# A change to a kernel

A Trainium2 kernel in raw Bass. Each change is traced through the code before it is run; then its result is given, and at the end why.

## The inputs

From the reference program:

~~~python
D_MODEL = 2048
BATCH = 1
SEQ = 256
DEPTH = 1
CHUNK = 64
H_A = 8
DK_A = 128
DV_A = 128
D_A = H_A * DK_A
H_B = 8
DH_B = 128
D_B = H_B * DH_B
N_PAST_CHUNKS = 8
BAND = N_PAST_CHUNKS + 1
REL_FUTURE = CHUNK - 1
REL_PAST = 2 * CHUNK - 1
N_REL = REL_FUTURE + REL_PAST + 1
D_FF = -(-8 * D_MODEL // (3 * 256)) * 256
N_IN = 4 * D_A + 3 * D_B + 2 * D_MODEL
EPS = 1e-6
HEAD_DIM = 128
MIX_WIDTH = D_MODEL
NSA_HEADS = MIX_WIDTH // 2 // HEAD_DIM
NSA_KV_GROUPS = 2
NSA_HPG = NSA_HEADS // NSA_KV_GROUPS
MOBA_HEADS = MIX_WIDTH // 2 // HEAD_DIM
CMP_LEN = 32
CMP_STRIDE = 16
CMP_HIDDEN = HEAD_DIM
SEL_LEN = 64
SEL_TOPK = 16
WINDOW = 512
MOBA_BLOCK = 256
MOBA_TOPK = 3
D_FF_2 = 4 * D_MODEL
ROPE_THETA = 10000.0
NSA_Q_CHUNK = 64
MOBA_Q_CHUNK = 16
NSA_Q_W = NSA_HEADS * HEAD_DIM
NSA_KV_W = NSA_KV_GROUPS * HEAD_DIM
NSA_GATE_W = 3 * NSA_HEADS
MOBA_W = MOBA_HEADS * HEAD_DIM
IN_WIDTHS = (NSA_Q_W,) + (NSA_KV_W,) * 6 + (NSA_GATE_W, MOBA_W, MOBA_W, MOBA_W)
def setup_inputs(seed=0):
    out = dict(first_inputs(seed))
    for name, value in second_inputs(seed + 1).items():
        if name != "x":
            out[name + "_2"] = value
    return out
def setup_inputs(seed=0):
    import zlib
    import numpy as np
    out = dict(_drawn_inputs(seed))
    spreads = {}
    factors = {'b_gate': 8.0,
     'norm_mix': 5.456,
     'norm_ffn': 15.317,
     'hgrn_lb_logits': 2.867,
     'hgrn_out_gain': 7.875,
     'q_gain': 8.0,
     'k_gain': 8.0,
     'rel_bias': 22.733,
     'b_ada_2': 12.529,
     'pre_norm_mix_2': 47.143,
     'post_norm_mix_2': 200.0,
     'cmp_k_pos_2': 64.0,
     'cmp_v_pos_2': 165.602,
     'pre_norm_ffn_2': 200.0,
     'post_norm_ffn_2': 200.0,
     'cmp_k_w1_2': 4.017,
     'cmp_k_w2_2': 4.114,
     'cmp_v_w1_2': 3.511,
     'cmp_v_w2_2': 2.873}
    for name, (base, spread) in spreads.items():
        noise = np.random.default_rng([zlib.crc32(name.encode()), seed]).standard_normal(out[name].shape)
        drawn = base * np.exp(spread * noise) if base else spread * noise
        out[name] = __import__('jax').numpy.asarray(drawn.astype(out[name].dtype))
    for name, factor in factors.items():
        out[name] = (out[name] * factor).astype(out[name].dtype)
    return out
~~~

## The kernel

This version passes the check below. Parts that the changes do not touch are left out, as marked.

~~~python
from contextlib import ExitStack
import numpy as np
import concourse.bass as bass
from concourse import mybir
F32 = mybir.dt.float32
F32R = mybir.dt.float32r
U8 = mybir.dt.uint8
ACT = mybir.ActivationFunctionType
ALU = mybir.AluOpType
AX = mybir.AxisListType
ds = bass.ds
P = 128
T = 256
TT = T // P
D = 2048
KT = D // P
# ... lines 17 to 27 left out
SCALE = float(P) ** -0.5
# ... lines 29 to 31 left out
KU = 2
GCOL = 512
# ... lines 34 to 83 left out
PHASES = {}
# ... lines 85 to 90 left out
        PHASES[name] = (v, g)
# ... lines 92 to 127 left out
def build(nc, A, out, scratch):
    with ExitStack() as ctx:
        def sb(name, shape, dt=F32):
            return ctx.enter_context(nc.sbuf_tensor(name, shape, dt))
        sems = {}
        def S(name):
            if name not in sems:
                sems[name] = ctx.enter_context(nc.semaphore(name))
            return sems[name]
# ... lines 137 to 139 left out
        hH = sb("hH", [P, KT, T], F32R)
        hL = sb("hL", [P, KT, T], F32R)
# ... lines 142 to 150 left out
        rs = sb("rs", [P, 6, TT])
# ... lines 152 to 157 left out
        mod = sb("mod", [P, 96])
        modA = sb("modA", [P, 4, KT])
# ... lines 160 to 163 left out
        acc = ctx.enter_context(nc.psum_tensor("acc", [P, 2, 2 * GCOL], F32))
        W = ctx.enter_context(nc.psum_tensor("W", [P, 4, 512], F32))
        Wf = W[:].rearrange("p a b -> p (a b)")
# ... lines 167 to 174 left out
        ident, ones, flip = C("ident"), C("ones"), C("flip")
# ... lines 176 to 192 left out
        sb3 = blk(10)[:, 0:3 * 384].rearrange("p (r n) -> p r n", r=3)
        pt2 = blk(11, 0.5)[:, 0:2 * 384].rearrange("p (r n) -> p r n", r=2)
        def tokens(ap):
# ... lines 196 to 201 stand in the diff
        act32 = blk(5)
        junk = blk(6).rearrange("p (c t n) -> p c t n", c=2, t=TT)
        O = tokens(blk(0, 2))
        OB = tokens(blk(8, 2))
        rowB = blk(7)
        h32 = tiles(blk(4, 2))
        turned = Wf[:, 0:2 * GCOL]
# ... lines 209 to 215 left out
        hidP = W[:, 3, 0:128].rearrange("p (k c) -> p k c", k=2)
# ... lines 217 to 223 left out
        turns = [blk(6)] * 5 + [blk(7)] * 4
        roped = [tokens(b[:, 0:1024]) for b in turns]
        swung = [tokens(b[:, 1024:2048]) for b in turns]
# ... lines 227 to 266 left out
        def _(sp):
# ... lines 268 to 281 left out
            def group(w, c0, units, k0=0):
                for u in range(units):
                    load(wv[w][:, k0 + u * KU:k0 + (u + 1) * KU, c0:c0 + GCOL])
# ... lines 285 to 295 left out
            sp.dma_start(col[:], A["cols"]).then_inc(S("cols_in"), 16)
# ... lines 297 to 374 left out
            def down(i):
# ... lines 376 to 391 left out
            for c in range(4):
                sp.wait_ge(S("x_done"), c + 1)
                sp.dma_start(cols(out.rearrange("(t p) n -> p t n", p=P), c), cols(X, c)).then_inc(S("stored"), 16)
            sp.wait_ge(S("stored"), 64)
        @block.gpsimd
        def _(pool):
            def gate_bias(n):
                src = bass.AP(A["b_gate"].tensor, n * GCOL, [[0, P], [1, GCOL]])
# ... lines 400 to 417 left out
            pool.wait_ge(S("att_s"), N_B)
            pool.dma_start(X, A["x"].rearrange("(t p) n -> p t n", p=P)).then_inc(S("x_again"), 16)
            pool.wait_ge(S("merged"), 4)
# ... lines 421 to 429 stand in the diff
            pl = Place()
            def hi():
                s, v = pl.u % NRAW, pl.v % NSPLIT
                act.wait_ge(landed[s], 16 * (pl.u // NRAW + 1) + pl.ou * (16 // NRAW))
                if pl.v >= NSPLIT:
                    act.wait_ge(S("w_used"), pl.v + pl.ov - NSPLIT + 1)
                act.activation(whi[:, v], raw[:, s], ACT.Copy).then_inc(S("w_hi"), 1)
                pl.u += 1
                pl.v += 1
                if pl.follows():
                    pl.past()
            def group(units=8, hooks={}, begin=0):
                for u in range(begin, units):
                    hi()
                    if u in hooks:
                        hooks[u]()
                pl.g += 1
            def full(g, v):
                act.wait_ge(S("w_used"), v)
                return acc[:, g % 2]
            def root_table():
                act.activation(unused[:], epsc, ACT.Sqrt)
            def token_square(k, c, src):
                if 4 * (k - 1) + c > 1:
                    act.wait_ge(S("nm_sq"), 4 * (k - 1) + c - 1)
                for t in range(TT):
                    ins = act.activation(junk[:, c % 2, t], cols(src, c)[:, t], ACT.Square, accum_out=ssq[:, c, t:t + 1])
                ins.then_inc(S("nm_sq"), 1)
            def root(k):
                act.wait_ge(S("nm_tot"), k)
                act.activation(rs[:, k], tot[:], ACT.Sqrt, bias=epsc, scale=1.0 / D).then_inc(S("nm_root"), 1)
# ... lines 461 to 477 stand in the diff
                    act.wait_ge(S(f"x_in{u // 2}"), 16)
                for j in (2 * u, 2 * u + 1):
                    ins = act.activation(hH[:, j], x0[:, j], ACT.Identity, scale=V("norm_mix", 1, j))
# ... lines 481 to 483 left out
            def first_norm():
# ... lines 485 to 489 left out
                act.activation(rs[:, 0], tot[:], ACT.Sqrt, bias=epsc, scale=1.0 / D).then_inc(S("nm_root"), 1)
# ... lines 491 to 494 left out
            def evac_sig(g, v, dst, sem):
                def run():
# ... lines 497 to 499 left out
                    for t in range(TT):
                        ins = act.activation(dst[:, t], a[:, t], ACT.Sigmoid, scale=rs[:, 0, t:t + 1])
# ... lines 502 to 513 left out
            def q_copy(i):
                def run():
                    act.wait_ge(S("fq_turn"), 2 + i + 1)
                    act.activation(half(qa, i), acc[:, i], ACT.Copy).then_inc(S("q_in"), 1)
# ... lines 518 to 554 left out
            def off_copy():
                act.wait_ge(S("lvl"), 9)
                act.activation(off, Wf[:, 0:H * P], ACT.Copy).then_inc(S("off_in"), 1)
            def head_square(k):
                def run():
                    src = (ob, qb, kb)[k]
                    if k == 0:
                        act.wait_ge(S("o_mm"), 1)
                        act.wait_ge(S("ext_out"), 16)
                        act.activation(ob, Wf, ACT.Copy).then_inc(S("o_in"), 1)
# ... lines 565 to 570 left out
            def head_root(k):
                def run():
                    act.wait_ge(S("hn_sum"), k + 1)
                    act.activation(rr[:, 0], rr[:, 2], ACT.Sqrt, bias=epsc, scale=1.0 / P).then_inc(S("hn_root"), 1)
# ... lines 575 to 580 left out
            def head_copy(k):
                def run():
                    x, g = ((qb, q_scale[:]), (kb, V("k_gain")))[k - 1]
                    act.wait_ge(S("hn_turn"), k + 1)
                    act.activation(x, Wf, ACT.Identity, scale=g).then_inc(S("hn_done"), 1)
# ... lines 586 to 597 left out
            def att(n, n0, n1):
# ... lines 599 to 603 left out
                if n0 <= n - 2 < n1:
# ... lines 605 to 609 left out
                    act.activation(pt2[:, m % 2, 0:width], W[:, 2, 0:width], ACT.Copy).then_inc(S("att_pt"), 1)
                if n0 <= n < n1:
                    kind = jobs[n][0]
                    act.wait_ge(S("att_neg"), n + 1)
                    for t, (a, b) in enumerate(parts(kind)):
                        p = sb3[:, n % 3, a:b]
                        ins = act.activation(p, p, ACT.Exp, bias=stat[:, 1, n % 3, t:t + 1],
                                             scale=1.0 if kind == "bias" else SCALE,
# ... lines 618 to 625 left out
            def yb_hi():
                act.wait_ge(S("w_used"), PHASES["gate_b"][0])
                act.wait_ge(S("att_y"), H)
                act.activation(yH[:], tiles(yb), ACT.Copy).then_inc(S("y_hi"), 1)
# ... lines 630 to 636 left out
            def merged_hi(c):
                act.wait_ge(S("w_used"), PHASES["proj_b"][0])
                act.wait_ge(S("m_turn"), c + 1)
                act.activation(hH[:, 4 * c:4 * c + 4], tiles(turned), ACT.Copy).then_inc(S("m_hi"), 1)
# ... lines 641 to 663 left out
            def evac_x1(c):
                def run():
                    act.wait_ge(S("h_turn"), c + 1)
                    if c == 0:
                        act.wait_ge(S("m_lo"), 4)
                    for m in range(4):
                        j = 4 * c + m
                        ins = act.activation(mT[:, j], turned[:, m * T:(m + 1) * T], ACT.Identity,
                                             scale=V("norm_ffn", 1, j))
                    ins.then_inc(S("h_ready"), 1)
                return run
            def hi_x1(c):
                def run():
                    act.wait_ge(S("w_used"), PHASES["out"][0] + 24 + 2 * c + 2)
# ... lines 678 to 701 left out
            def ffn1(begin, down, n):
                if down:
# ... lines 704 to 707 left out
                    act.activation(yH[:, 0:GT], tiles(turned), ACT.Copy).then_inc(S("ff_hi"), 1)
# ... lines 709 to 714 left out
                if not down:
# ... lines 716 to 719 left out
                if down:
                    for _ in range(8):
                        hi()
                pl.g += 6 if down else 2
# ... lines 724 to 727 left out
            pl.leave(10, 32, 24, 6, 1)
            act.wait_ge(S("ff_turn"), 11)
            act.activation(yH[:, GT:], tiles(turned), ACT.Copy).then_inc(S("ff_hi"), 1)
# ... lines 731 to 745 stand in the diff
                def run():
                    act.wait_ge(S("w_used"), v)
                    act.activation(dst, tokens(acc[:, g % 2])[:, :, T:], ACT.Copy).then_inc(S("kv_in"), 1)
                return run
            def headed(e, g, dst, width=1024):
                def run():
                    act.wait_ge(S("rope_turn"), e + 1)
                    act.activation(dst, acc[:, g % 2, 0:width], ACT.Copy).then_inc(S("headed"), 1)
                return run
            v2, gg = PHASES["cmp_kv"][0], PHASES["cmp_kv"][1]
# ... lines 756 to 758 left out
            def x_hi(kind):
                def run():
                    act.wait_ge(S("cx"), kind + 1)
                    src = cx[:, kind * 1024:kind * 1024 + 960].rearrange("p (l c) -> p l c", c=30)
                    act.activation(cxp[kind][:, :, 0], src, ACT.Copy).then_inc(S("cx_hi"), 1)
# ... lines 764 to 770 left out
            def gates_sig():
                act.wait_ge(S("gates_mm"), 1)
                act.activation(gateT, W[0:N_GATE, 2, 0:T], ACT.Sigmoid).then_inc(S("gates_sig"), 1)
# ... lines 774 to 777 left out
            def kvc_copy():
                act.wait_ge(S("cmp_kv"), 1)
# ... lines 780 to 819 left out
            act.activation(yH[:], tiles(on), ACT.Copy).then_inc(S("y_hi"), 1)
            pl.g += 1
            n = N_N
            gw, vw = PHASES["wo"][1], PHASES["wo"][0]
            def wo_copy(i):
                return evac_copy(gw + i, vw + 4 * (i + 1), cols(O, i), "wo_in", False)
# ... lines 826 to 839 left out
            act.activation(hH[:, 0:8], tiles(om), ACT.Copy).then_inc(S("om_hi"), 1)
            pl.g += 1
            def square_o(c):
                def run():
                    act.wait_ge(S("o_sum"), c + 1)
                    token_square(3, c, O)
                return run
            def row_copy(n):
                def run():
# ... lines 849 to 854 stand in the diff
            pl.phase("ffn2_first")
            hi()
# ... lines 857 to 871 stand in the diff
            def up(begin, n, prev):
                for u in range(begin, 4):
                    hi()
# ... lines 875 to 886 left out
                act.activation(gtmp, acc[:, pl.g % 2], ACT.Relu).then_inc(S("f2_relu"), 1)
# ... lines 888 to 890 left out
            def second(n, downs, last=False):
# ... lines 892 to 896 left out
                act.activation(gtmp, acc[:, (pl.g + 1) % 2], ACT.Relu).then_inc(S("f2_relu"), 1)
# ... lines 898 to 932 left out
        def _(pe):
# ... lines 934 to 937 left out
            def group(units, xh, xl, free, k0=0, ready=None, hooks={}):
                for name, value in free:
                    pe.wait_ge(S(name), value)
                a = acc[:, pl.g % 2]
                for u in range(units):
                    if ready:
                        ready(u)
                    v = pl.v % NSPLIT
                    def products(x, w, start, stop):
                        for k in range(KU):
                            kt = k0 + u * KU + k
                            first = start and u == 0 and k == 0
                            last = stop and u == units - 1 and k == KU - 1
                            wt = w[:, v, k * GCOL:(k + 1) * GCOL]
                            for t in range(TT):
                                ins = mm(a[:, t * GCOL:(t + 1) * GCOL], x[:, kt, t * P:(t + 1) * P], wt, first, last)
                        return ins
                    pe.wait_ge(S("w_hi"), pl.v + pl.ov + 1)
                    products(xh, whi, True, False)
                    products(xl, whi, False, False)
                    pe.wait_ge(S("unit_done"), pl.u + pl.ou + 1)
                    products(xh, wlo, False, True).then_inc(S("w_used"), 1)
                    pl.u += 1
                    pl.v += 1
                    if pl.follows() and pl.past():
                        ada_sum()
                    if u in hooks:
                        hooks[u]()
                pl.g += 1
            def ada_sum():
# ... lines 968 to 973 left out
                for m in range(GT):
                    o = modP[:, ds((a + pl.oa) * GT + m, 1)] if pl.looping else modP[:, a * GT + m:a * GT + m + 1]
                    ins = mm(o, adaacc[:, m * P:(m + 1) * P], one, True, True)
# ... lines 977 to 984 stand in the diff
                    for t in range(TT):
                        ins = pe.transpose(ps[:, m * T + t * P:m * T + (t + 1) * P], src[:, t, m * P:(m + 1) * P], ident)
                ins.then_inc(S(sem), 1)
            def spread(n, a):
                if n % 2:
                    pe.wait_ge(S("row_in"), n)
                else:
                    pe.wait_ge(S("row_cols"), n // 2 + 1)
                for j in range(8):
# ... lines 994 to 1006 stand in the diff
                        pe.wait_ge(S("f_in"), 2)
                        pe.wait_ge(S("q_in"), 2)
                        pe.wait_ge(S("mod_in"), 1)
# ... lines 1010 to 1013 left out
                    if l < 8:
                        for j in range(2 * H):
                            c = slice(j * P, (j + 1) * P)
# ... lines 1017 to 1023 left out
            def hgrn_out():
                pe.wait_ge(S("off_in"), 1)
                pe.wait_ge(S("i_in"), 2)
                for h in range(H):
                    c = slice(h * P, (h + 1) * P)
# ... lines 1029 to 1133 left out
            def y_ready(index):
                def run(u):
                    if u == 0:
                        pe.wait_ge(S("y_lo"), index)
# ... lines 1138 to 1157 left out
            def turn_x1(c):
# ... lines 1159 to 1161 left out
                if c:
                    pe.wait_ge(S("h_ready"), c)
                turn(cols(X, c), turned, "h_turn")
            pl.phase("out")
            for i in range(4):
                hooks = {3: lambda: turn_x1(i - 1)} if i else {1: turn_merged(3)}
                group(8, hH, hL, (("pb_in", 3 + i) if i < 2 else ("x1", i - 1),), ready=merged_ready, hooks=hooks)
            def turn_act(n):
                pe.wait_ge(S("ff_act"), n)
                turn(tokens(act32[:, 0:1024]), turned, "ff_turn")
            def ffn1(n, free, down, hooks={}):
                pl.phase("ffn1" if down else "ffn1_first")
                group(8, hH, hL, free[0:1], ready=None if down else h_ready(1), hooks=hooks)
                group(8, hH, hL, free[1:2])
                if down:
                    down1(n, (("ff_g", n + 1), ("ff_act", n + 1)))
            def down1(n, free, last=False):
                pe.wait_ge(S("ff_lo"), n)
                for g in range(4):
                    if g == 2 and not last:
                        turn_act(n + 1)
                    group(2, yH, yL, free[g:g + 1] if g < 2 else (("ff_sum", (n - 1) * 4 + g - 1),),
                          k0=GT if last else 0)
            ffn1(0, (("x1", 3), ("x1", 4)), False, hooks={1: lambda: turn_x1(3)})
            ffn1(1, (("ff_g", 1), ("ff_act", 1)), True, hooks={1: lambda: turn_act(1)})
            with pe.Fori(0, 9) as i:
                pl.enter(i, 32, 24, 6, 1)
# ... lines 1189 to 1195 stand in the diff
                    for m in range(heads):
                        for t in range(TT):
                            ins = pe.transpose(acc[:, g % 2, m * T + t * P:m * T + (t + 1) * P],
                                               roped[e][:, t, m * P:(m + 1) * P], ident)
# ... lines 1200 to 1206 stand in the diff
            def cmp_unit(kind, u):
                def run():
                    if u == 0:
                        pe.wait_ge(S("cx_lo"), kind + 1)
                    pe.wait_ge(S("unit_done"), pl.u + 1)
                    for k in range(8):
                        c, x = slice(k * P, (k + 1) * P), cxp[kind][:, u * 8 + k]
# ... lines 1214 to 1220 left out
            def gates_mm():
                pe.wait_ge(S("wg_lo"), 1)
                pe.wait_ge(S("mod_in"), 2)
                for k in range(KT):
                    o = W[0:N_GATE, 2, 0:T]
                    mm(o, wgh[:, k], hH[:, k], k == 0, False)
                    mm(o, wgh[:, k], hL[:, k], False, False)
                    ins = mm(o, wgl[:, k], hH[:, k], False, k == KT - 1)
                ins.then_inc(S("gates_mm"), 1)
            def gates_turn():
                pe.wait_ge(S("gates_sig"), 1)
                for t in range(TT):
                    ins = pe.transpose(W[:, 2, t * N_GATE:(t + 1) * N_GATE], gateT[:, t * P:(t + 1) * P],
                                       ident[0:N_GATE, 0:N_GATE])
                ins.then_inc(S("gates_turn"), 1)
            def compressed():
# ... lines 1237 to 1240 left out
                ins.then_inc(S("cmp_kv"), 1)
# ... lines 1242 to 1249 left out
            for j in range(6):
# ... lines 1251 to 1262 left out
                elif j <= 4:
                    hooks[3] = rope_turn(4 + j, gg + 4 + j)
                group(8, hH, hL, frees[j], hooks=hooks)
# ... lines 1266 to 1268 left out
            for i, at in enumerate(((2, 3), (0, 2, 3), (0, 2, 3), (0, 2, 3))):
# ... lines 1270 to 1273 left out
                group(4, yH, yL, frees[i:i + 1], ready=y_ready(3), hooks=hooks)
# ... lines 1275 to 1277 left out
            def om_ready(u):
                if u == 0:
                    pe.wait_ge(S("om_lo"), 1)
# ... lines 1281 to 1287 stand in the diff
                    pe.wait_ge(S("f2_lo"), 2 * n - 1)
                turn(tokens(act32[:, h * 1024:(h + 1) * 1024]), turned, "f2_turn")
            def down2(n, free, hooks={}, last=False):
                pe.wait_ge(S("f2_lo"), 2 * n)
                for g in range(4):
                    group(4, hH if last else yH, hL if last else yL,
# ... lines 1294 to 1300 stand in the diff
                    hooks = {0: {2: lambda: turn_square(n + 1, 0)}, 1: {3: lambda: turn_square(n + 1, 1)}} if last else {}
                    down2(n, (("f2_relu", 2 * n + 1), ("f2_relu", 2 * n + 2)), hooks)
            ffn2(0, (("o_sum", 3), ("o_sum", 4)), False)
            ffn2(1, (("f2_relu", 1), ("f2_relu", 2)), True)
            with pe.Fori(0, 2) as i:
                pl.enter(i, 72, 64, 12, 1)
                for r in range(2):
                    ffn2(i * 2 + (r + 2), (("f2_sum", i * 8 + (4 * r + 3)), ("f2_sum", i * 8 + (4 * r + 4))), True)
            pl.leave(2, 72, 64, 12, 1)
            for n in (6, 7):
                ffn2(n, (("f2_sum", 4 * n - 5), ("f2_sum", 4 * n - 4)), True, last=n == 7)
            down2(8, (("f2_sum", 27), ("f2_sum", 28)), {0: {2: lambda: spread(2, 3)}, 1: {2: lambda: spread(3, 3)}}, last=True)
        @block.vector
        def _(dve):
# ... lines 1315 to 1320 left out
            def lo(n=1):
                for _ in range(n):
                    s, v = pl.u % NRAW, pl.v % NSPLIT
                    dve.wait_ge(S("w_hi"), pl.v + pl.ov + 1)
                    dve.tensor_tensor(wlo[:, v], raw[:, s], whi[:, v].bitcast(F32), ALU.subtract)\
                       .then_inc(S("unit_done"), 1)
                    pl.u += 1
                    pl.v += 1
                    if pl.follows():
                        ada_unit()
            def ada_unit():
                s = pl.u % NRAW
                dve.wait_ge(landed[s], 16 * (pl.u // NRAW + 1) + pl.ou * (16 // NRAW))
                for e in range(2):
# ... lines 1335 to 1339 left out
                    else:
# ... lines 1341 to 1344 left out
                        ins = dve.scalar_tensor_tensor(out=o, in0=w, scalar=c, in1=o, op0=ALU.mult, op1=ALU.add)
# ... lines 1346 to 1348 left out
            def modulation(n, c0, c1):
                dve.wait_ge(S("ada_sum"), n)
                dve.tensor_tensor(mod[:, c0:c1], modP[:, c0:c1], V("b_ada", c1 - c0, c0), ALU.add)\
# ... lines 1352 to 1354 left out
            def scaled(a, gain, scale, add):
                return dve.scalar_tensor_tensor(out=modA[:, a], in0=mod[:, scale:scale + 16], scalar=add,
                                                in1=V(gain, 16), op0=ALU.add, op1=ALU.mult)
            def group(units=8, hooks={}, begin=0):
                for u in range(begin, units):
                    lo()
                    if u in hooks:
                        hooks[u]()
                pl.g += 1
            def token_total(k):
                dve.wait_ge(S("nm_sq"), 4 * k)
                dve.tensor_reduce(tot[:], ssq[:].rearrange("p c t -> p t c"), AX.X, ALU.add).then_inc(S("nm_tot"), 1)
            def token_rstd(k):
                dve.wait_ge(S("nm_root"), k + 1)
                dve.reciprocal(rs[:, k], rs[:, k]).then_inc(S("rs_in"), 1)
                dve.wait_ge(S("rs_in"), k)
            def h_low(index, h32, c):
# ... lines 1372 to 1404 stand in the diff
                    ins = dve.scalar_tensor_tensor(out=hL[:, j], in0=x0[:, j], scalar=V("norm_mix", 1, j),
                                                   in1=hH[:, j].bitcast(F32), op0=ALU.mult, op1=ALU.subtract)
                ins.then_inc(S("x_lo"), 1)
# ... lines 1408 to 1419 left out
            dve.tensor_tensor(lb[:, 0], l0, lb[:, 2], ALU.subtract)
            dve.tensor_tensor(lb[:, 1], l1, lb[:, 2], ALU.subtract).then_inc(S("lb_step"), 1)
            def first_rstd():
                dve.wait_ge(S("nm_root"), 1)
                dve.reciprocal(rs[:, 0], rs[:, 0]).then_inc(S("rs0_in"), 1)
                dve.wait_ge(S("rs0_in"), 1)
            def bounds():
                then(dve.tensor_scalar(q_scale[:], V("q_gain"), SCALE, None, ALU.mult))
# ... lines 1428 to 1430 left out
                then(dve.tensor_tensor(lb[:, 4], lb[:, 0], lb[:, 3], ALU.mult))
                then(dve.tensor_scalar(lb[:, 5], lb[:, 4], -1.0, 1.0, ALU.mult, ALU.add))
# ... lines 1433 to 1476 left out
            def diff(l):
# ... lines 1478 to 1483 left out
                else:
                    v = bc.rearrange("p (h t s) -> p h t s", h=H, t=TT)[:, :, 0]
                    dve.tensor_tensor(Cb.rearrange("p (h t s) -> p h t s", h=H, t=TT)[:, :, 0], v,
                                      v[:, :, P - 1:P].to_broadcast([P, H, P]), ALU.subtract).then_inc(S("c_diff"), 1)
# ... lines 1488 to 1492 left out
            def decayed(l):
                def run():
# ... lines 1495 to 1498 left out
                    dve.tensor_tensor(v[:, :, 1], v[:, :, 1], qv[:, :, 1], ALU.mult).then_inc(S("c_done"), 1)
# ... lines 1500 to 1537 left out
            def y_low(n, src):
                dve.wait_ge(S("y_hi"), n)
                dve.tensor_tensor(yL[:], tiles(src), yH[:].bitcast(F32), ALU.subtract).then_inc(S("y_lo"), 1)
# ... lines 1541 to 1585 left out
                    dve.tensor_scalar(stat[:, 1, r], stat[:, 0, r], -1.0 if kind == "bias" else -SCALE, None, ALU.mult)\
# ... lines 1587 to 1589 left out
            def by_gate_a(i):
                def run():
                    m = cols(M, i)
                    dve.wait_ge(S("gate_in"), i + 1)
                    dve.wait_ge(S("w_used"), PHASES["proj_a"][0] + 4 * (i + 1))
                    dve.tensor_tensor(m, m, tokens(acc[:, (PHASES["proj_a"][1] + i) % 2]), ALU.mult).then_inc(S("pa_in"), 1)
                return run
            def by_gate_b(i):
                def run():
                    g, m = cols(sgb, i), cols(M, i)
                    dve.wait_ge(S("gate_in"), i + 5)
                    dve.wait_ge(S("w_used"), PHASES["proj_b"][0] + 4 * (i + 1))
                    dve.tensor_tensor(g, g, tokens(acc[:, (PHASES["proj_b"][1] + i) % 2]), ALU.mult).then_inc(S("pb_in"), 1)
# ... lines 1603 to 1615 left out
            def merged_low(c):
                q = slice(4 * c, 4 * c + 4)
                dve.wait_ge(S("m_hi"), c + 1)
                dve.tensor_tensor(hL[:, q], tiles(turned), hH[:, q].bitcast(F32), ALU.subtract).then_inc(S("m_lo"), 1)
# ... lines 1620 to 1623 left out
            def add_x(i):
                def run():
                    if i == 0:
                        dve.wait_ge(S("x_again"), 16)
                    dve.wait_ge(S("w_used"), PHASES["out"][0] + 8 * (i + 1))
                    x = cols(X, i)
                    dve.tensor_tensor(x, x, tokens(acc[:, (PHASES["out"][1] + i) % 2]), ALU.add).then_inc(S("x1"), 1)
# ... lines 1631 to 1657 left out
            def product_low(n, q=slice(0, GT)):
                dve.wait_ge(S("ff_hi"), n)
                dve.tensor_tensor(yL[:, q], tiles(turned), yH[:, q].bitcast(F32), ALU.subtract).then_inc(S("ff_lo"), 1)
            def add_down(g, n, v):
                dve.wait_ge(S("w_used"), v)
                dve.wait_ge(S("ff_sum"), (n - 1) * 4 + g) if not isinstance(n, int) or (n - 1) * 4 + g > 0 else None
                x = cols(X, g)
                dve.tensor_tensor(x, x, tokens(acc[:, (PHASES["ffn1"][1] + g) % 2]), ALU.add).then_inc(S("ff_sum"), 1)
            def ffn1(n, begin, before, down):
# ... lines 1667 to 1697 left out
                if down:
                    dve.wait_ge(S("ff_turn"), n)
                gated(tokens(act32[:, 0:1024]), acc[:, (PHASES["ffn1"][1] + 1) % 2], "ff_act")
                if down:
                    lo(2)
                    add_down(0, n, here() - 4)
                    lo(2)
                    add_down(1, n, here() - 4)
# ... lines 1706 to 1711 left out
            product_low(11, slice(GT, 2 * GT))
            lo(2)
            add_down(2, 10, pl.v - 4)
            lo(2)
            add_down(3, 10, pl.v - 4)
            lo(2)
            add_down(0, 11, pl.v - 4)
            lo(2)
            add_down(1, 11, pl.v - 4)
            modulation(15, 8, 60)
            scaled(0, "pre_mix", 16, 1.0)
# ... lines 1723 to 1732 stand in the diff
                def run():
                    dve.wait_ge(S("w_used"), v)
                    if e in (0, 3, 4):
                        dve.wait_ge(S("kv_in"), (0, 3, 4).index(e) + 1)
# ... lines 1737 to 1740 left out
                    a, r, w = h(tokens(acc[:, g % 2])), h(roped[e]), h(swung[e])
                    d = P // 2
                    dve.tensor_tensor(r, a, tab("cos"), ALU.mult)
                    dve.tensor_tensor(w[..., 0:d], a[..., d:P], tab("sin")[..., 0:d], ALU.mult)
                    then(dve.tensor_tensor(w[..., d:P], a[..., 0:d], tab("sin")[..., d:P], ALU.mult))
                    dve.tensor_tensor(r, r, w, ALU.add).then_inc(S("roped"), 1)
                return run
            def blocks(kind):
                def run():
                    dve.wait_ge(S("headed"), 1)
                    base = arena[:, 0:1]
                    src = bass.AP(base.tensor, base.offset + kind * 2 * T,
                                  [list(base.ap[0]), [1, CMP_LEN], [T, 2], [CMP_STRIDE, N_CMP]])
# ... lines 1754 to 1765 left out
            def hidden_sum():
                dve.wait_ge(S("w_used"), PHASES["selwin"][0] + 16)
# ... lines 1768 to 1814 left out
            dve.tensor_tensor(hL[:, 0:8], tiles(om), hH[:, 0:8].bitcast(F32), ALU.subtract).then_inc(S("om_lo"), 1)
            pl.g += 1
            def wo_add(i):
                def run():
                    dve.wait_ge(S("wo_in"), i + 1)
                    dve.wait_ge(S("w_used"), PHASES["wo"][0] + 16 + 4 * (i + 1))
                    o = cols(O, i)
                    dve.tensor_tensor(o, o, tokens(acc[:, (PHASES["wo"][1] + i) % 2]), ALU.add).then_inc(S("o_sum"), 1)
                return run
            def by_row(c, summed, rows):
                def run():
                    dve.wait_ge(S(summed[0]), summed[1] + c + 1)
                    dve.wait_ge(S("row_in"), rows + (1 if c < 2 else 2))
                    r = rowB[:, c * GCOL:(c + 1) * GCOL].unsqueeze(1).to_broadcast([P, TT, GCOL])
                    dve.tensor_tensor(cols(OB, c), cols(O, c), r, ALU.mult).then_inc(S("by_row"), 1)
                return run
            group(4, hooks={3: wo_add(0)})
# ... lines 1832 to 1841 stand in the diff
                token_total(k)
                token_rstd(k)
                dve.wait_ge(S("by_row"), rows)
                for c in range(4):
                    for t in range(TT):
                        x = cols(X, c)[:, t]
                        ins = dve.scalar_tensor_tensor(out=x, in0=cols(OB, c)[:, t], scalar=rs[:, k, t:t + 1], in1=x,
                                                       op0=ALU.mult, op1=ALU.add)
# ... lines 1850 to 1856 stand in the diff
                if not isinstance(n[1], int) or n[1] > 2:
                    dve.wait_ge(S("f2_turn"), n[1] - 2)
                o = act32[:, i * 1024:(i + 1) * 1024]
                dve.tensor_tensor(o, gtmp, gtmp, ALU.mult).then_inc(S("f2_act"), 1)
            def square_low(n, h, lo=yL, hi=yH):
                q = slice(4 * h, 4 * h + 4)
                dve.wait_ge(S("f2_hi"), 2 * n - 1 + h)
                dve.tensor_tensor(lo[:, q], tiles(turned), hi[:, q].bitcast(F32), ALU.subtract).then_inc(S("f2_lo"), 1)
            def add_down2(g, n, v):
# ... lines 1866 to 1870 left out
                o = cols(O, g)
                dve.tensor_tensor(o, o, tokens(acc[:, (PHASES["ffn2"][1] + g) % 2]), ALU.add).then_inc(S("f2_sum"), 1)
            def ffn2(n, begin, before, down, last=False):
                here = lambda: pl.v + pl.ov
                if down:
                    pl.phase("ffn2")
# ... lines 1877 to 1879 left out
                if down:
                    square_low(n, 0)
                lo(3)
                if down:
# ... lines 1884 to 1948 left out
~~~

## The check

Each version is built for the chip and then run in the instruction-level simulator with its race detector on. The run must end, and the outputs must be finite and agree with the reference within bounds. A version can fail by a data race, a semaphore race, a deadlock, NaN or inf, wrong values, a read of memory that it has not written, or a refusal by the build. The simulator fills memory that was never written with NaN and refuses most reads of bytes that still belong to an earlier tile.

## Change 1, to the kernel above

~~~diff
--- before.py
+++ after.py
@@ -196,6 +196,11 @@
             return ap.rearrange("p (t n) -> p t n", t=TT)
         def cols(ap, c):
             return ap[:, :, c * GCOL:(c + 1) * GCOL]
+        def ring(u, g):
+            b = W[:, u % 2] if u % 4 < 2 else acc[:, g % 2, u % 2 * GCOL:(u % 2 + 1) * GCOL]
+            return b.rearrange("p (k t) -> p k t", t=T)
+        def base(index):
+            return 4 if index == 2 else 12
         X = tokens(blk(2, 2))
         gtmp = blk(4, 0.5)
         gt2 = tokens(gtmp)
@@ -421,9 +426,9 @@
             pool.dma_start(wg, wv["w_in_2"][:, :, DA + 3 * GCOL:DA + 3 * GCOL + N_GATE]).then_inc(S("wg_in"), 16)
             pool.dma_start(w2[:, 0], A["cmp_k_w2_2"]).then_inc(S("wg_in"), 16)
             pool.dma_start(w2[:, 1], A["cmp_v_w2_2"]).then_inc(S("wg_in"), 16)
-            pool.wait_ge(S("h_lo"), 8)
+            pool.wait_ge(S("h_lo"), base(3))
             pool.memset(hid.rearrange("p k g c -> p (k g c)"), 0.0).then_inc(S("hid_zero"), 1)
-            pool.wait_ge(S("h_lo"), 12)
+            pool.wait_ge(S("h_lo"), base(3) + 8)
             pool.memset(blk(0, 2), 0.0).then_inc(S("o_zero"), 1)
         @block.scalar
         def _(act):
@@ -461,17 +466,11 @@
             def norm_hi(k, c, h32):
                 act.wait_ge(S("h_ready"), 4 * (k - 1) + c + 1)
                 act.activation(hH[:, 4 * c:4 * c + 4], h32[:, 4 * c:4 * c + 4], ACT.Copy).then_inc(S("h_hi"), 1)
-            def modulated(index, a, shift, odd):
-                for c in range(4):
-                    ps = odd if c % 2 else turned
-                    act.wait_ge(S("h_turn"), 4 * (index - 1) + c + 1)
-                    for m in (2, 3):
-                        j = 4 * c + m
-                        ins = act.activation(h32[:, j], ps[:, m * T:(m + 1) * T], ACT.Identity,
-                                             scale=modA[:, a, j:j + 1], bias=mod[:, shift + j:shift + j + 1])
-                    ins.then_inc(S("h_part"), 1)
-                    act.wait_ge(S("h_part"), 4 * (index - 2) + c + 1)
-                    norm_hi(index, c, h32)
+            def modulated(index):
+                for u in range(8):
+                    q = slice(KU * u, KU * (u + 1))
+                    act.wait_ge(S("h_mod"), 8 * (index - 2) + u + 1)
+                    act.activation(hH[:, q], h32[:, q], ACT.Copy).then_inc(S("h_hi"), 1)
             act.wait_ge(S("cols_in"), 16)
             for u in range(8):
                 if u % 2 == 0:
@@ -731,15 +730,15 @@
             for _ in range(8):
                 hi()
             pl.g += 4
-            for c, ahead in enumerate((0, 2, 2, 0)):
+            root_table()
+            for c, ahead in enumerate((0, 2, 1, 0)):
                 for _ in range(ahead):
                     hi()
-                if c == 3:
-                    root_table()
                 act.wait_ge(S("ff_sum"), 40 + c + 1)
                 token_square(2, c, X)
             root(2)
-            modulated(2, 0, 0, acc[:, (PHASES["cmp_kv"][1] + 1) % 2])
+            hi()
+            modulated(2)
             act.wait_ge(S("wg_in"), 48)
             act.activation(wgh[:], wg[:], ACT.Copy).then_inc(S("wg_hi"), 1)
             def values(g, v, dst):
@@ -849,6 +848,7 @@
                     act.wait_ge(S("row_mm"), n + 1)
                     act.activation(rowB[:, n % 2 * 1024:(n % 2 + 1) * 1024], turned, ACT.Copy).then_inc(S("row_in"), 1)
                 return run
+            root_table()
             group(4, hooks={3: row_copy(0)})
             group(4, hooks={1: square_o(0), 3: row_copy(1)})
             group(4, hooks={1: square_o(1)})
@@ -857,15 +857,14 @@
             hi()
             square_o(2)()
             hi()
-            hi()
-            root_table()
             square_o(3)()
             root(3)
             for c in range(4):
                 act.wait_ge(S("x_mix"), c + 1)
                 token_square(4, c, X)
             root(4)
-            modulated(3, 2, 48, acc[:, (PHASES["ffn2"][1] + 1) % 2])
+            hi()
+            modulated(3)
             def turned_hi(n, h, dst):
                 act.wait_ge(S("f2_turn"), 2 * n - 1 + h)
                 act.activation(dst[:, 4 * h:4 * h + 4], tiles(turned), ACT.Copy).then_inc(S("f2_hi"), 1)
@@ -977,8 +976,10 @@
                 ins.then_inc(S("ada_sum"), 1)
             def h_ready(index):
                 def run(u):
-                    if u % 2 == 0:
-                        pe.wait_ge(S("h_lo"), 4 * (index - 1) + u // 2 + 1)
+                    if index > 1:
+                        pe.wait_ge(S("h_lo"), base(index) + u + 1)
+                    elif u % 2 == 0:
+                        pe.wait_ge(S("h_lo"), u // 2 + 1)
                 return run
             def turn(src, ps, sem):
                 for m in range(GT):
@@ -994,13 +995,21 @@
                     w = modA[:, a, n % 2 * 8 + j:n % 2 * 8 + j + 1].to_broadcast([P, P])
                     ins = mm(turned[:, j * P:(j + 1) * P], w, ident, True, True)
                 ins.then_inc(S("row_mm"), 1)
-            def modulated(index, odd):
-                for c in range(4):
-                    pe.wait_ge(S("xn"), 4 * (index - 2) + c + 1)
-                    if c >= 2:
-                        pe.wait_ge(S("h_ready"), 4 * (index - 1) + c - 1)
-                        pe.wait_ge(S("h_part"), 4 * (index - 2) + c - 1)
-                    turn(cols(O, c), odd if c % 2 else turned, "h_turn")
+            def turn_unit(index, u, g):
+                pe.wait_ge(S("xn"), 8 * (index - 2) + u + 1)
+                if u >= 4:
+                    pe.wait_ge(S("h_mod"), 8 * (index - 2) + u - 3)
+                for k in range(KU):
+                    for t in range(TT):
+                        ins = pe.transpose(ring(u, g)[:, k, t * P:(t + 1) * P],
+                                           O[:, t, (KU * u + k) * P:(KU * u + k + 1) * P], ident)
+                ins.then_inc(S("h_turn"), 1)
+            def modulated(index, g):
+                for u in range(4):
+                    turn_unit(index, u, g)
+                def later(u):
+                    return lambda: turn_unit(index, u, g)
+                return {u: later(u + 4) for u in range(4)}
             def level(l):
                 def run():
                     if l == 0:
@@ -1189,7 +1198,7 @@
                 ffn1(i + 2, (("ff_sum", i * 4 + 3), ("ff_sum", i * 4 + 4)), True)
             pl.leave(9, 32, 24, 6, 1)
             down1(11, (("ff_sum", 39), ("ff_sum", 40)), last=True)
-            modulated(2, acc[:, (PHASES["cmp_kv"][1] + 1) % 2])
+            turns2 = modulated(2, PHASES["cmp_kv"][1] + 1)
             def rope_turn(e, g, heads=GT):
                 def run():
                     pe.wait_ge(S("roped"), e + 1)
@@ -1200,7 +1209,7 @@
                     ins.then_inc(S("rope_turn"), 1)
                 return run
             gg = PHASES["cmp_kv"][1]
-            group(8, hH, hL, (("ff_sum", 43),), ready=h_ready(2))
+            group(8, hH, hL, (("ff_sum", 43),), ready=h_ready(2), hooks=turns2)
             pl.phase("qn")
             group(8, hH, hL, (("ff_sum", 44),), hooks={2: rope_turn(0, gg)})
             group(8, hH, hL, (("headed", 1),), hooks={2: rope_turn(1, gg + 1)})
@@ -1281,7 +1290,7 @@
             for i in range(4):
                 hooks = {2: lambda: spread(i, 1)} if i < 2 else {}
                 group(4, hH, hL, frees[i:i + 1], ready=om_ready, hooks=hooks)
-            modulated(3, acc[:, (PHASES["ffn2"][1] + 1) % 2])
+            turns3 = modulated(3, PHASES["ffn2"][1] + 1)
             def turn_square(n, h):
                 pe.wait_ge(S("f2_act"), 2 * n - 1 + h)
                 if h:
@@ -1294,7 +1303,7 @@
                           free[g:g + 1] if g < 2 else (("f2_sum", (n - 1) * 4 + g - 1),), hooks=hooks.get(g, {}))
             def ffn2(n, free, down, last=False):
                 pl.phase("ffn2" if down else "ffn2_first")
-                turns = {1: lambda: turn_square(n, 0), 4: lambda: turn_square(n, 1)} if down else {}
+                turns = {1: lambda: turn_square(n, 0), 4: lambda: turn_square(n, 1)} if down else turns3
                 group(8, hH, hL, free[0:1], ready=None if down else h_ready(3), hooks=turns)
                 group(8, hH, hL, free[1:2])
                 if down:
@@ -1372,33 +1381,34 @@
                 dve.wait_ge(S("h_hi"), 4 * (index - 1) + c + 1)
                 q = slice(4 * c, 4 * c + 4)
                 dve.tensor_tensor(hL[:, q], h32[:, q], hH[:, q].bitcast(F32), ALU.subtract).then_inc(S("h_lo"), 1)
-            def modulated(k, index, a, shift, odd):
-                def scale(c):
+            def modulated(k, index, a, shift, g, between={}):
+                def scale(u):
+                    q = slice(KU * P * u, KU * P * (u + 1))
                     for t in range(TT):
-                        ins = dve.tensor_scalar(cols(O, c)[:, t], cols(X, c)[:, t], rs[:, k, t:t + 1], None, ALU.mult)
+                        ins = dve.tensor_scalar(O[:, t, q], X[:, t, q], rs[:, k, t:t + 1], None, ALU.mult)
                     ins.then_inc(S("xn"), 1)
-                def evac(c):
-                    dve.wait_ge(S("h_turn"), 4 * (index - 1) + c + 1)
-                    ps = odd if c % 2 else turned
-                    for m in (0, 1):
-                        j = 4 * c + m
-                        ins = dve.tensor_scalar(h32[:, j], ps[:, m * T:(m + 1) * T], modA[:, a, j:j + 1],
+                def evac(u):
+                    dve.wait_ge(S("h_turn"), base(index) + u + 1)
+                    for m in range(KU):
+                        j = KU * u + m
+                        ins = dve.tensor_scalar(h32[:, j], ring(u, g)[:, m], modA[:, a, j:j + 1],
                                                 mod[:, shift + j:shift + j + 1], ALU.mult, ALU.add)
-                    ins.then_inc(S("h_ready"), 1)
+                    ins.then_inc(S("h_mod"), 1)
+                def low(u):
+                    dve.wait_ge(S("h_hi"), base(index) + u + 1)
+                    q = slice(KU * u, KU * (u + 1))
+                    dve.tensor_tensor(hL[:, q], h32[:, q], hH[:, q].bitcast(F32), ALU.subtract).then_inc(S("h_lo"), 1)
                 token_total(k)
                 token_rstd(k)
                 scale(0)
                 scale(1)
-                evac(0)
-                scale(2)
-                h_low(index, h32, 0)
-                evac(1)
-                scale(3)
-                h_low(index, h32, 1)
-                evac(2)
-                h_low(index, h32, 2)
-                evac(3)
-                h_low(index, h32, 3)
+                for u in range(8):
+                    evac(u)
+                    if u < 6:
+                        scale(u + 2)
+                    low(u)
+                    if u in between:
+                        between[u]()
             def x_low(u):
                 dve.wait_ge(S("x_hi"), u + 1)
                 for j in (2 * u, 2 * u + 1):
@@ -1723,10 +1733,10 @@
             scaled(1, "post_mix", 32, 0.0).then_inc(S("row_cols"), 1)
             lo(2)
             add_down(2, 11, pl.v - 4)
-            lo(2)
-            add_down(3, 11, pl.v - 4)
+            lo(1)
+            add_down(3, 11, pl.v - 3)
             dve.wait_ge(S("row_cols"), 1)
-            modulated(2, 2, 0, 0, acc[:, (PHASES["cmp_kv"][1] + 1) % 2])
+            modulated(2, 2, 0, 0, PHASES["cmp_kv"][1] + 1, {0: lo})
             dve.wait_ge(S("wg_hi"), 1)
             dve.tensor_tensor(wgl[:], wg, wgh[:].bitcast(F32), ALU.subtract).then_inc(S("wg_lo"), 1)
             def rotated(e, g, v, heads=GT):
@@ -1832,10 +1842,11 @@
             for i in range(2, 4):
                 group(4, hooks={2: by_row(i - 2, ("o_sum", 0), 0), 3: wo_add(i - 1)})
             pl.phase("ffn2_first")
-            lo(4)
+            lo(2)
             modulation(20, 60, 80)
             then(scaled(2, "pre_ffn", 64, 1.0))
             by_row(2, ("o_sum", 0), 0)()
+            lo(1)
             wo_add(3)()
             by_row(3, ("o_sum", 0), 0)()
             def post_norm(k, rows, sem):
@@ -1850,7 +1861,7 @@
                     ins.then_inc(S(sem), 1)
             post_norm(3, 4, "x_mix")
             dve.wait_ge(S("x_mix"), 4)
-            modulated(4, 3, 2, 48, acc[:, (PHASES["ffn2"][1] + 1) % 2])
+            modulated(4, 3, 2, 48, PHASES["ffn2"][1] + 1, {0: lo})
             def square(n):
                 i = n[0]
                 dve.wait_ge(S("f2_relu"), n[1])
~~~

### Trace

1. Inventory, in diff order.
 - Build level: adds `ring(u, g)` (W banks 0 and 1, or the two banks of `acc[:, g % 2]`) and `base(index)` (4 for index 2, 12 otherwise).
 - Pool: the `h_lo` thresholds go from 8 and 12 to 12 and 20.
 - ACT `modulated`: only copies `h32` to `hH` per unit, waiting on `h_mod`.
 - ACT before index 2: `root_table` earlier, `hi` counts 0,2,1,0 plus one after `root(2)`.
 - ACT before index 3: `root_table` earlier, one `hi` moved after `root(4)`.
 - PE: `h_ready` is per unit; `turn_unit` and `modulated` issue four units up front and four as hooks of the next group.
 - PE callers: `turns2` in cmp_kv, `turns3` in ffn2_first.
 - DVE `modulated`: eight units, with `between={0: lo}`.
 - DVE callers: `lo(1)`, `pl.v - 3`; then `lo(2)`, modulation, `lo(1)`.

2. Do the semaphore bases agree? Index 1 gives four increments each to `h_turn`, `h_hi` and `h_lo` (`norm_hi`, `h_low` and `turn_x1`, c=0..3). Index 2 adds eight, 5..12. Index 3 adds eight, 13..20. `base(2)=4` and `base(3)=12` match. `xn` and `h_mod` start at 0: index 2 uses 1..8, index 3 uses 9..16, as `8 * (index - 2) + u + 1` says. Pool waits 12 (index 2 finished) and 20 (index 3 finished), the same points as before. The memset of `blk(0, 2)`, which is `O`, at 20 follows every read of `O` by `turn_unit`, since `low(7)` follows `evac(7)`, which follows `h_turn` 20.

3. Ring shapes. A unit is KU*T = 512 fp32, one 2 KiB bank. u=0,1 use W0, W1; u=2,3 use the halves `0:512` and `512:1024` of acc; u=4..7 repeat. `turn_unit(4)` waits `h_mod` 8*(index-2)+1, the end of `evac(0)`; u=7 waits for `evac(3)`. So no bank is rewritten while DVE reads it. The Trainium skill's PSUM page says that two engines on one bank and quadrant at once collide; each ring bank passes from PE to DVE through `h_turn` and back through `h_mod`.

4. Can the acc half collide with the group running beside it? cmp_kv uses parity gg, the ring uses gg+1. The old content of gg+1 is the last group of `down1(11)`, read by `add_down(3, 11)`. DVE runs that before `scale(2)`, and `token_total` waits on squares that wait for `ff_sum` 44. The qn group then writes parity gg+1 after cmp_kv unit 7 waited `h_lo` 12, behind `evac(7)`. For index 3, the first group of ffn2_first (`free[0:1]`), beside which the ring runs, has the parity of `PHASES["ffn2"][1]`; the other half held wo's last group, read by `wo_add(3)` before `post_norm`. W0 and W1 were last read by `row_copy(1)`, covered by `by_row`'s `row_in` wait. Both cases are ordered.

5. Can PE and DVE deadlock? DVE order: scale0, scale1, evac0, scale2, low0, `lo`, evac1, scale3, low1, evac2, scale4, low2, evac3, scale5, low3, evac4, and so on. PE order: turn0, turn1, turn2 (`xn` 3, after evac0), turn3 (`xn` 4, after evac1), product unit 0 (`h_lo` base+1, low0), turn4 (`xn` 5, after evac2), unit 1 (low1), turn5 (`xn` 6, after evac3), unit 2, turn6 (`xn` 7, after evac4, which needs only turn4), unit 3, turn7 (`xn` 8, after evac5, which needs turn5). evac6 and evac7 need turn6 and turn7, which come after products 2 and 3. Product 3 needs the fourth unit's `unit_done`, which the `lo` in `between[0]` supplies after low0. Products 4..7 gate nothing inside DVE's `modulated`. The order has no cycle.

6. Does the weight count balance for index 2? Let V be cmp_kv's first v. `add_down(1, 11, pl.v - 4)` waits for V-4, so `pl.v` = V there. `lo(2)` gives V+2 and `add_down(2)` waits V-2. `lo(1)` gives V+3 and `pl.v - 3` = V, the former value. The fourth comes from `between`. ACT gives 2+1+1. The fourth `hi` (v=V+3) needs `w_used` V+4-NSPLIT. The old code did it before `square(2)`, ahead of any cmp_kv product, so NSPLIT is at least 4 and the threshold is at most V. PE reaches V with `ff_sum` 42, which DVE gives before `lo(1)`. `hi` precedes ACT's `modulated`, so low0 and the later `lo` both find their increments.

7. Index 3: may modulation(20) come after only two `lo`? The question is whether the ada units for sum 20 could sit behind the third or fourth `lo`. PE issues `ada_sum` after the product of the preceding weight unit. A sum following an ffn2_first product would need `h_lo` of index 3, which needs `modA[:, 2]` from this very modulation; the passing version could not end that way. So sum 20 follows a wo product, and DVE has finished wo's units at `pl.phase("ffn2_first")`. DVE's third `lo` needs ACT's third `hi`, after `square_o(2)`, which waits `o_sum` 3 from `wo_add(2)` in the group before. The fourth `hi` follows `root(4)` and precedes `modulated(3)`. Counts: DVE 2+1+1, ACT 3+1 (the first is the `hi()` after `pl.phase`).

8. Same-engine and buffer hazards. `low(u)` reads `h32` after `h_hi`, which ACT gives after `h_mod`, so the DVE read-after-write is fenced. Removed ACT waits: `h_turn`, `h_part`, `h_ready`; ACT no longer reads PSUM, `modA` or `mod`. The write of `hH` is behind `h_mod`, behind `h_turn`, behind all earlier matmuls, which complete in program order. `X` after `post_norm` is fenced by the `x_mix` 4 wait, and `modA` by `row_cols` and `then`. The later Relu into `gtmp`, which aliases `h32`, waits for a group that needed every `h_lo`.

9. Names and operands. `base = arena[:, 0:1]` inside `blocks` is local to its `run`, so it does not hide the function elsewhere in print. ffn2's local `turns` is assigned in both arms, and `turns3` exists before the call. DVE `tensor_scalar` has one PSUM tensor input, SBUF pointer scalars and an fp32 output, which is legal. `later` binds its own `u`. `root_table` writes only `unused`.

10. Left-out lines could hold another wait on `h_lo`, `h_turn` or `h_ready` with an old count; none is printed. SP's load order beside the later fourth unit is partly unseen too.

11. Weighing: no fault follows from the printed lines. The riskiest new access is `turn_unit(4..7)` writing ring banks inside a group while DVE evacuates; `pe.wait_ge(S("h_mod"), 8 * (index - 2) + u - 3)` closes it, and unit 7's `h_lo` wait protects the next group's acc half. The forecast is that the version passes.

Verdict before the run: it passes the check (chance of passing: 85 in 100).

### Result

The version passed the check.

## Why change 1 passed

A near version failed with a data race:

~~~text
PsumBankConflict: PSUM bank conflict (core 0): Activation READ(W) and the earlier DVE READ(W) both use PSUM bank 4, partitions 0-31, and nothing orders them: the earlier instruction is DVE instruction #1088 and engine Activation is only synchronized with DVE instructions through #1084.
[cut]
~~~

From that version to this one:

~~~diff
--- before.py
+++ after.py
@@ -467,12 +467,9 @@
                 act.wait_ge(S("h_ready"), 4 * (k - 1) + c + 1)
                 act.activation(hH[:, 4 * c:4 * c + 4], h32[:, 4 * c:4 * c + 4], ACT.Copy).then_inc(S("h_hi"), 1)
-            def modulated(index, a, shift, g):
+            def modulated(index):
                 for u in range(8):
-                    act.wait_ge(S("h_turn"), base(index) + u + 1)
-                    for k in range(KU):
-                        j = KU * u + k
-                        ins = act.activation(hH[:, j], ring(u, g)[:, k], ACT.Identity,
-                                             scale=modA[:, a, j:j + 1], bias=mod[:, shift + j:shift + j + 1])
-                    ins.then_inc(S("h_hi"), 1)
+                    q = slice(KU * u, KU * (u + 1))
+                    act.wait_ge(S("h_mod"), 8 * (index - 2) + u + 1)
+                    act.activation(hH[:, q], h32[:, q], ACT.Copy).then_inc(S("h_hi"), 1)
             act.wait_ge(S("cols_in"), 16)
             for u in range(8):
@@ -742,5 +739,5 @@
             root(2)
             hi()
-            modulated(2, 0, 0, PHASES["cmp_kv"][1] + 1)
+            modulated(2)
             act.wait_ge(S("wg_in"), 48)
             act.activation(wgh[:], wg[:], ACT.Copy).then_inc(S("wg_hi"), 1)
@@ -868,5 +865,5 @@
             root(4)
             hi()
-            modulated(3, 2, 48, PHASES["ffn2"][1] + 1)
+            modulated(3)
             def turned_hi(n, h, dst):
                 act.wait_ge(S("f2_turn"), 2 * n - 1 + h)
@@ -1002,5 +999,4 @@
                 pe.wait_ge(S("xn"), 8 * (index - 2) + u + 1)
                 if u >= 4:
-                    pe.wait_ge(S("h_hi"), base(index) + u - 3)
                     pe.wait_ge(S("h_mod"), 8 * (index - 2) + u - 3)
                 for k in range(KU):
@@ -1401,5 +1397,4 @@
                 def low(u):
                     dve.wait_ge(S("h_hi"), base(index) + u + 1)
-                    dve.wait_ge(S("h_mod"), 8 * (index - 2) + u + 1)
                     q = slice(KU * u, KU * (u + 1))
                     dve.tensor_tensor(hL[:, q], h32[:, q], hH[:, q].bitcast(F32), ALU.subtract).then_inc(S("h_lo"), 1)
~~~

Each ring unit fills one PSUM bank: KU times T is 512 fp32, 2 KiB. It holds because only one engine evacuates it. DVE's `evac` waits for `h_turn` and reads `ring(u, g)[:, m]`. ACT waits for `h_mod` at `8 * (index - 2) + u + 1` and then reads only `h32`, in SBUF. PE rewrites a bank only after `h_mod` at `8 * (index - 2) + u - 3`, so unit 4 waits for `evac(0)`.

In the near version ACT's `modulated` waited for the same `h_turn` count and read `ring(u, g)[:, k]` itself, with nothing between it and DVE's read. The message names two reads of W in bank 4. `acc` takes four banks if allocation starts at bank 0, so this is likely `W[:, 0]`, unit 0 or 4; the message names no unit.

The deciding rule is in the message and in the Trainium skill's PSUM page: two engines on one bank and quadrant at once collide, reads against reads included. The earlier kernel also shared evacuation, but DVE took m 0 and 1 and ACT took m 2 and 3, which lie in different banks.

On a chip. No chip run of this version is shown, and a pass in the simulator leaves that open.

The trace in hindsight. Step 3 decided it: each ring bank passes from PE to DVE by `h_turn` and back by `h_mod`; step 8 adds that "ACT no longer reads PSUM". The bank size, the semaphore bases 4 and 12, and the `V` counts recount correctly. Step 4 names the last reader of W0 and W1 only for index 3; for index 2 DVE's `product_low(11, ...)` read precedes the scaling. Step 7 infers the place of sum 20, and step 10 leaves unseen waits and SP's load order open, all on left-out lines. The pass settles these for the simulator, along with the possible deadlock in step 5.

To carry over. When an evacuation is regrouped so that a unit fills exactly one PSUM bank, check that only one engine reads that bank between the matmul's signal and its reuse, or that a semaphore orders the two readers.
